# A change to a kernel

A Trainium2 kernel in raw Bass. Each change is traced through the code before it is run; then its result is given, and at the end why.

## The inputs

From the reference program:

~~~python
D_MODEL = 1024
BATCH = 1
SEQ = 1024
DEPTH = 1
GRID_W = 64
N_MIXERS = 3
HEAD_DIM = 64
D_FF = 4 * D_MODEL
D_PLE = 256
NA_HEADS = D_MODEL // HEAD_DIM
NA_KH_MAX = 8
NA_KW = 16
GQA_HEADS = D_MODEL // HEAD_DIM
GQA_KV_HEADS = GQA_HEADS // 4
GQA_GROUP = GQA_HEADS // GQA_KV_HEADS
Q_BLOCK = 128
ROPE_THETA = 10000.0
ML_HEADS = 8
ML_DV = D_MODEL // ML_HEADS
ML_DQK = ML_DV // 2
ML_CHUNK = 64
N_A = (DEPTH + N_MIXERS - 1) // N_MIXERS
N_B = (DEPTH + N_MIXERS - 2) // N_MIXERS
N_C = DEPTH // N_MIXERS
DN_ALPHA = (2 * DEPTH) ** 0.25
DN_BETA = (8 * DEPTH) ** -0.25
EPS = 1e-6
kernel_name = 'hybrid_natten_gqa_mlstm_encoder'
~~~

The reference program's inputs, by name, type and shape:

~~~text
x: float32 [1, 1024, 1024]
p: float32 [1, 1, 1024, 256]
na_w_qkv: float32 [1, 1024, 3072]
na_rpb: float32 [1, 16, 15, 31]
na_w_o: float32 [1, 1024, 1024]
gq_w_qkv: float32 [0, 1024, 1536]
gq_q_norm: float32 [0, 64]
gq_k_norm: float32 [0, 64]
gq_w_o: float32 [0, 1024, 1024]
ml_w_in: float32 [0, 1024, 3104]
ml_b_gates: float32 [0, 32]
ml_norm_g: float32 [0, 1024]
ml_w_o: float32 [0, 1024, 1024]
ln1_g: float32 [1, 1024]
ln1_b: float32 [1, 1024]
w_ff1: float32 [1, 1024, 4096]
w_ff2: float32 [1, 4096, 1024]
ln2_g: float32 [1, 1024]
ln2_b: float32 [1, 1024]
w_ple_gate: float32 [1, 1024, 1024]
w_ple_proj: float32 [1, 256, 1024]
~~~

## The kernel

This version passes the check below. Parts that the changes do not touch are left out, as marked.

~~~python
from contextlib import ExitStack
import numpy as np
import concourse.bass as bass
from concourse import mybir
P = 128
D = 1024
T = 1024
HEAD = 64
HEADS = D // HEAD
PAIRS = HEADS // 2
GRID_W = 64
ROWS = T // GRID_W
KH, KW = 8, 16
GC = 8
GROUPS = T // P
KC = D // P
HALF = 512
# ... lines 18 to 33 left out
GROUP_MMS = KC * len(PASSES)
FILL = 6 * GROUP_MMS
FILL_STEPS = STEPS - 1
EVAC_STEP = [(GROUP_MMS * (gi + 1) - 1) * FILL_STEPS // FILL + 1 for gi in range(6)]
# ... lines 38 to 59 left out
def build_program(nc, x, p, w_qkv, rpb, w_o, ln1_g, ln1_b, w_ff1, w_ff2, ln2_g, ln2_b, w_gate, w_proj, mask, out):
    with ExitStack() as ctx:
        S = Shared()
        S.raw = ctx.enter_context(nc.sbuf_tensor("weight_raw", [P, 4, D], F32))
        S.ident = ctx.enter_context(nc.sbuf_tensor("identity", [P, P], F32))
        S.act = [ctx.enter_context(nc.sbuf_tensor(f"act_T_{n}", [P, KC, T], F32R)) for n in ("hi", "lo")]
        S.ps = [ctx.enter_context(nc.psum_tensor(f"bank{i}", [P, HALF], F32)) for i in range(8)]
        S.oT = nc.dram_tensor("attention_T", [PAIRS, P, T], F32).ap()
        S.rpb_rows = nc.dram_tensor("rpb_rows", [GC, HEADS, DR, 3 * GC], F32).ap()
        S.rpb_stored = ctx.enter_context(nc.semaphore("rpb_rows_stored"))
        S.raw_in, S.wo_in, S.ff_in = ([ctx.enter_context(nc.semaphore(f"{n}_raw_in{i}")) for i in range(4)]
                                      for n in ("qkv", "w_o", "mlp"))
        S.x1 = nc.dram_tensor("x_after_attention", [GROUPS, P, D], F32).ap()
# ... lines 73 to 83 left out
def transpose_input(nc, S, x, w_qkv, rpb):
    with ExitStack() as ctx:
# ... lines 86 to 95 left out
        def _(sp):
            for g in range(GROUPS):
                sp.dma_start(xin[:, g, :], token_tile(x, g)).then_inc(x_in[g], 16)
                if g in (1, 3, 5):
                    kind = g // 2
                    sp.dma_start(S.raw[:, kind, :].rearrange("p (k n) -> p k n", k=KC),
# ... lines 102 to 123 left out
        def dest(part, g, q):
            return S.act[part][:, 4 * q:4 * q + 4, g * P:(g + 1) * P]
# ... lines 126 to 128 left out
        def _(act):
            for n, (g, q) in enumerate(tiles):
                act.wait_ge(turned, n + 1)
                nc.scalar.activation(dest(0, g, q), tile(n), ACT.Copy).then_inc(hi_done, 1)
            for kind in (V_, K_):
                act.wait_ge(S.raw_in[kind], 16)
                nc.scalar.activation(S.w[0][:, kind, :, :], S.raw[:, kind, :].rearrange("p (k n) -> p k n", k=KC),
                                     ACT.Copy).then_inc(S.w_hi, 1)
        @block.vector
        def _(dve):
            for n, (g, q) in enumerate(tiles):
                dve.wait_ge(hi_done, n + 1)
                nc.vector.tensor_tensor(dest(1, g, q), tile(n), dest(0, g, q).bitcast(F32),
                                        ALU.subtract).then_inc(lo_done, 1)
            for kind in (V_, K_):
                dve.wait_ge(S.w_hi, kind + 1)
                nc.vector.tensor_tensor(S.w[1][:, kind, :, :], S.raw[:, kind, :].rearrange("p (k n) -> p k n", k=KC),
                                        S.w[0][:, kind, :, :].bitcast(F32), ALU.subtract).then_inc(S.w_lo, 1)
# ... lines 147 to 149 left out
def attention(nc, S, w_qkv, mask, w_o):
    with ExitStack() as ctx:
        def sb(name, shape, dt=F32):
            return ctx.enter_context(nc.sbuf_tensor(name, shape, dt))
        def sem(name):
            return ctx.enter_context(nc.semaphore(name))
        q_st = sb("q_hi_lo", [P, 2, 2, T], F32R)
        k_st = [sb(f"k_{n}_twice", [P, 2, 2, T], F32R) for n in ("hi", "lo")]
        v_T = sb("v_T", [P, T])
        v_cat = sb("v_hi_lo", [P, 2, GROUPS, 2, 2, HEAD], F32R)
        bias_in = sb("bias_in", [P, 2, ROWS, 3 * GC])
        bias_inner = sb("bias_inner", [P, 2, NB])
        bias_full = sb("bias_full", [P, 2, NB])
        col_mask = sb("column_mask", [P, NB])
        score = sb("negated_scores", [P, 2, NB])
        nmax = sb("negated_max", [P, 4])
        total = sb("exp_total", [P, 4])
        recip = sb("total_reciprocal", [P, 4])
        spare = sb("spare", [P, 1])
        prob = sb("probabilities", [P, 4, NB])
        pT = [sb(f"prob_T_{n}", [P, 4, NB], F32R) for n in ("hi", "lo")]
        o_low = sb("out_low_part", [P, 2, HALF])
        o_st = sb("out_T", [P, T])
        proj_full = sem("proj_full")
        proj_free = sem("proj_free")
        proj_hi = sem("proj_hi_done")
        bias_loaded = [sem(f"bias_loaded{h}") for h in range(2)]
        mask_loaded = sem("mask_loaded")
        bias_reset = sem("bias_reset")
        bias_ready = sem("bias_ready")
        score_full = sem("score_full")
        score_done = sem("score_done")
# ... lines 182 to 187 stand in the diff
        turned = sem("tile_turned")
        turned_hi = sem("tile_hi_done")
        turned_lo = sem("tile_lo_done")
        pv_done = sem("pv_done")
        low_done = sem("out_low_done")
        out_done = sem("out_done")
        out_stored = sem("out_stored")
        block = ctx.enter_context(nc.Block())
        w, w_hi, w_lo = S.w, S.w_hi, S.w_lo
        proj_ps, score_ps, tile_ps, out_ps = S.ps[0:2], S.ps[2:4], S.ps[4:6], S.ps[6:8]
        Q_SCALE = HEAD ** -0.5
        def pT_part(buf, g, first, count):
            slot = (g + first) % 4
            base = buf[:, slot, (1 - first) * P:(2 - first) * P]
            return bass.AP(base.tensor, base.offset, [list(base.ap[0]), [NB - P, count], [1, P]])
# ... lines 203 to 209 left out
        def _(sp):
            def value(v):
                return in_register(sp, v)
            def load_w(kind, offset):
                sp.dma_start(S.raw[:, kind, :].rearrange("p (k n) -> p k n", k=KC),
                             qkv_chunk(w_qkv, kind, offset)).then_inc(S.raw_in[kind], 16)
            def load_bias(h, offset, built):
                built = value(built)
                for qr in range(ROWS):
                    r0 = min(max(qr - KH // 2, 0), ROWS - KH)
                    start = value(offset + (r0 - qr + KH - 1) * 3 * GC)
                    if qr == 0:
                        sp.wait_ge(bias_ready, built)
# ... lines 223 to 228 stand in the diff
            sp.wait_ge(S.rpb_stored, 16 * GC)
            sp.sem_inc(bias_ready, 2)
            for h in range(2):
                load_bias(h, h * DR * 3 * GC, 2)
            for kind in range(3):
# ... lines 234 to 239 stand in the diff
                if loads:
                    column = value(j * P + 2 * P)
                    for kind in range(3):
                        split = value(3 * j + (3 + kind + 1))
# ... lines 244 to 251 stand in the diff
            pairs_loop(sp, body)
            sp.wait_ge(w_lo, 3 * PAIRS)
            for n in range(4):
                load_rows(sp, S, n, w_o, n * P).then_inc(S.wo_in[n], 16)
            sp.wait_ge(out_stored, 16 * (PAIRS + 1))
        @block.gpsimd
        def _(pool):
            nc.gpsimd.memset(bias_in[:, :, :, :], MASKED).then_inc(bias_reset, 1)
            pool.wait_ge(mask_loaded, 16)
            def split(slot, kind, count):
                pool.wait_ge(w_hi, count)
                nc.gpsimd.tensor_tensor(w[1][:, slot, :, :], S.raw[:, kind, :].rearrange("p (k n) -> p k n", k=KC),
                                        w[0][:, slot, :, :].bitcast(F32), ALU.subtract).then_inc(w_lo, 1)
            def build_bias(h, loads):
                pool.wait_ge(bias_loaded[h], loads)
                src = bias_in[:, h, :, :].rearrange("p r (d c) -> p d r c", d=3)
                shape = dict(d=3, r=ROWS)
                nc.gpsimd.tensor_tensor(bias_inner[:, h, :].rearrange("p (d r c) -> p d r c", **shape), src,
                                        col_mask[:, :].rearrange("p (d r c) -> p d r c", **shape), ALU.add)
                nc.gpsimd.tensor_copy(bias_full[:, h, :].rearrange("p (d r c) -> p d r c", **shape), src)\
                    .then_inc(bias_ready, 1)
            for h in range(2):
                build_bias(h, 16 * ROWS)
            split(0, Q_, 3)
            split(1, V_, 4)
            def body(j, par, more, loads):
                if more:
                    split((par + 1 + K_) % 2, K_, 3 * j + (3 + K_ + 1))
                    split((par + 1 + Q_) % 2, Q_, 3 * j + (3 + Q_ + 1))
                    pool.wait_ge(score_done, UNITS * j + (GROUPS + 2))
                    build_bias(0, 16 * ROWS * j + 2 * 16 * ROWS)
                if loads:
                    split(par % 2, V_, 3 * j + (6 + V_ + 1))
                if more:
                    pool.wait_ge(score_done, UNITS * j + (UNITS + 2))
                    build_bias(1, 16 * ROWS * j + 2 * 16 * ROWS)
            pairs_loop(pool, body)
        @block.scalar
        def _(act):
            def split(slot, kind, loads):
                act.wait_ge(S.raw_in[kind], loads)
                nc.scalar.activation(w[0][:, slot, :, :], S.raw[:, kind, :].rearrange("p (k n) -> p k n", k=KC),
                                     ACT.Copy).then_inc(w_hi, 1)
            def evac(par, jn, gi):
                kind, t = gi // 2, gi % 2
                if kind == V_:
                    return
                act.wait_ge(proj_full, 6 * jn + (gi + 1))
                dst = q_st if kind == Q_ else k_st[0]
                for h in range(2):
# ... lines 302 to 313 stand in the diff
                                     proj_ps[t][:, :].rearrange("p (g h d) -> p g h d", g=4, h=2),
                                     ACT.Copy).then_inc(v_hi, 1)
            def turned_tile(j, u):
                g = u % GROUPS
                act.wait_ge(turned, UNITS * j + (u + 1))
                act.wait_ge(pv_done, UNITS * j + (u + 1))
                for first, count in runs_of(g):
                    at = first - blocks_of(g)[0]
                    last = nc.scalar.activation(pT_part(pT[0], g, first, count),
                                                tile_ps[u % 2][:, at * P:(at + count) * P].rearrange(
                                                    "p (b q) -> p b q", b=count), ACT.Copy)
# ... lines 325 to 332 left out
            def out_low(j, h, b):
                act.wait_ge(pv_done, UNITS * j + (GROUPS * h + (5 if b == 0 else 8) + 3))
                act.wait_ge(out_done, 4 * j + (2 * h + b + 1))
                nc.scalar.activation(o_low[0:HEAD, b, :], out_ps[b][HEAD:P, :], ACT.Copy).then_inc(low_done, 1)
            act.sem_inc(exp_done, 2)
            act.wait_ge(proj_full, 2)
            split(0, Q_, 16)
            for t in range(2):
# ... lines 341 to 347 stand in the diff
            def body(j, par, more, loads):
                for s in range(STEPS + 1):
                    if 3 <= s < UNITS + 3:
                        turned_tile(j, s - 3)
                    for h, b in out_evac_at(s):
                        out_low(j, h, b)
                    if more and s in EVAC_STEP:
                        evac(1 - par, j + 1, EVAC_STEP.index(s))
                    if more and s - 1 in V_TURN_STEP:
                        turned_v(1 - par, j + 1, V_TURN_STEP.index(s - 1))
                    if s < UNITS:
# ... lines 359 to 366 stand in the diff
                        act.wait_ge(proj_full, 6 * j + (6 + 2))
                        split((par + 1 + Q_) % 2, Q_, 16 * j + 32)
                    if loads and s == EVAC_STEP[3] + 1:
                        act.wait_ge(proj_full, 6 * j + (6 + 4))
                        split(par % 2, V_, 16 * j + 48)
            pairs_loop(act, body)
        @block.vector
        def _(dve):
            def evac(par, jn, gi):
                kind, t = gi // 2, gi % 2
                cols = slice(t * HALF, (t + 1) * HALF)
                src = proj_ps[gi % 2]
                if kind == V_:
                    dve.wait_ge(proj_full, 6 * jn + (gi + 1))
                    nc.vector.tensor_copy(v_T[:, cols], src[:, :]).then_inc(proj_free, 1)
                    return
                dve.wait_ge(proj_hi, 8 * jn + (2 * (gi - 2) + 2))
                low, high = slice(0, HEAD), slice(HEAD, P)
                if kind == Q_:
                    for own, other, h in ((low, high, 0), (high, low, 1)):
                        last = nc.vector.scalar_tensor_tensor(
                            out=q_st[other, par, h, cols], in0=src[own, :], scalar=Q_SCALE,
                            in1=q_st[own, par, h, cols].bitcast(F32), op0=ALU.mult, op1=ALU.subtract)
                    last.then_inc(proj_free, 1)
                    return
                for own, h in ((low, 0), (high, 1)):
# ... lines 393 to 404 stand in the diff
                nc.vector.tensor_tensor(dst[:, :, :, 1, :], proj_ps[t][:, :].rearrange("p (g h d) -> p g h d", g=4, h=2),
                                        dst[:, :, :, 0, :].bitcast(F32), ALU.subtract).then_inc(v_lo, 1)
            def turned_tile(j, u):
                dve.wait_ge(turned_hi, UNITS * j + (u + 1))
                g = u % GROUPS
                for first, count in runs_of(g):
                    at = first - blocks_of(g)[0]
                    last = nc.vector.tensor_tensor(
                        pT_part(pT[1], g, first, count),
                        tile_ps[u % 2][:, at * P:(at + count) * P].rearrange("p (b q) -> p b q", b=count),
                        pT_part(pT[0], g, first, count).bitcast(F32), ALU.subtract)
                last.then_inc(turned_lo, 1)
            def add_bias(j, u):
# ... lines 418 to 428 left out
                nc.vector.tensor_tensor_reduce(out=score[:, u % 2, 0:n], in0=score_ps[u % 2][:, 0:n], in1=table,
                                               scale=-1.0, scalar=3e38, op0=ALU.add, op1=ALU.min,
                                               accum_out=nmax[:, u % 4:u % 4 + 1]).then_inc(score_done, 1)
            def normalise(j, u):
# ... lines 433 to 436 left out
                nc.vector.tensor_scalar(prob[:, u % 4, 0:n], prob[:, u % 4, 0:n], recip[:, u % 4:u % 4 + 1], None,
                                        ALU.mult).then_inc(prob_ready, 1)
            def out_sum(j, h, b):
# ... lines 440 to 442 left out
                nc.vector.tensor_tensor(o_st[HEAD * h:HEAD * (h + 1), b * HALF:(b + 1) * HALF],
                                        out_ps[b][0:HEAD, :], o_low[0:HEAD, b, :], ALU.add).then_inc(out_done, 1)
            for credit, n in ((proj_free, 2), (score_done, 2), (turned_lo, 2), (out_done, 2)):
                dve.sem_inc(credit, n)
            for gi in (0, 1):
                evac(0, 0, gi)
            for t in range(2):
# ... lines 450 to 457 stand in the diff
                        normalise(j, s - 1)
                    if 3 <= s < UNITS + 3:
                        turned_tile(j, s - 3)
                    for h, b in out_evac_at(s):
                        out_sum(j, h, b)
                    if more and s in EVAC_STEP:
                        evac(1 - par, j + 1, EVAC_STEP.index(s))
                    if more and s - 1 in V_TURN_STEP:
# ... lines 466 to 473 stand in the diff
            def project(par, jn, first, last):
                for m in range(first, last):
                    gi, i = divmod(m, GROUP_MMS)
                    kind, t = gi // 2, gi % 2
                    k, (wp, ap) = i // len(PASSES), PASSES[i % len(PASSES)]
                    if i == 0:
                        if t == 0:
                            pe.wait_ge(w_lo, 3 * jn + (kind + 1))
                        pe.wait_ge(proj_free, 6 * jn + (gi + 1))
                        if kind == K_:
                            pe.wait_ge(v_lo, 2 * jn + (t + 1))
                    mm = nc.tensor.matmul(proj_ps[gi % 2][:, :], w[wp][:, (par + kind) % 2, k, :],
                                          S.act[ap][:, k, t * HALF:(t + 1) * HALF],
# ... lines 487 to 489 left out
            def turn_v(jn, t):
                pe.wait_ge(proj_free, 6 * jn + (t + 1 + 2))
                for i in range(4):
                    mm = nc.tensor.transpose(proj_ps[t][:, i * P:(i + 1) * P],
                                             v_T[:, t * HALF + i * P:t * HALF + (i + 1) * P], S.ident[:, :])
# ... lines 495 to 498 left out
                for i in range(len(blocks_of(u % GROUPS))):
                    mm = nc.tensor.transpose(tile_ps[u % 2][:, i * P:(i + 1) * P],
                                             prob[:, u % 4, i * P:(i + 1) * P], S.ident[:, :])
                mm.then_inc(turned, 1)
            def scores(par, j, u):
                h, g = u // GROUPS, u % GROUPS
                keys = blocks_of(g)
# ... lines 506 to 511 stand in the diff
                                          k_st[part][:, par, h, cols], start=(part == 0), stop=(part == 1))
                mm.then_inc(score_full, 1)
            def weigh_v(par, j, h, k):
                u = GROUPS * h + min(k + 1, GROUPS - 1)
                pe.wait_ge(turned_lo, UNITS * j + (u + 1 + 2))
                if k == 0:
                    if h == 0:
# ... lines 519 to 523 left out
                for b in range(2):
# ... lines 525 to 527 left out
                    for part in range(2):
                        at = mine[0] - (k - 1)
                        mm = nc.tensor.matmul(
                            out_ps[b][:, (mine[0] - 4 * b) * P:(mine[-1] + 1 - 4 * b) * P],
                            v_cat[:, par, k, h, :, :].rearrange("p a d -> p (a d)"),
                            pT[part][:, k % 4, at * P:(at + len(mine)) * P],
                            start=(part == 0 and k == (0 if b == 0 else 3)),
                            stop=(part == 1 and k == (4 if b == 0 else 7)), skip_group_check=True)
# ... lines 536 to 541 left out
            def body(j, par, more, loads):
                for s in range(STEPS):
                    if more and s < FILL_STEPS:
# ... lines 545 to 549 left out
                    if more and s in V_TURN_STEP:
                        turn_v(j + 1, V_TURN_STEP.index(s))
# ... lines 552 to 554 left out
def load_rows(sp, S, slot, a, row, rows=1, cols=D, column=0):
    width = a.shape[-1]
    src = bass.AP(a.tensor, a.offset + row * width + column, [[width, P], [P * width, rows], [1, cols]])
    return sp.dma_start(S.raw[:, slot, :].rearrange("p (k n) -> p k n", k=rows), src)
def broadcast_row(a):
    return bass.AP(a.tensor, a.offset, [[0, P], [1, D]])
LN_STEPS = 6
def layer_norm_start(nc, dve, row, stats, mv, chain, at):
    for h in range(2):
        nc.vector.bn_stats(stats[:, h, :], row[:, h * HALF:(h + 1) * HALF]).then_inc(chain, 1)
    dve.wait_ge(chain, at + 2)
    nc.vector.memset(mv[:, 5:6], 0.0)
# ... lines 567 to 578 stand in the diff
            return ctx.enter_context(nc.sbuf_tensor(name, shape, dt))
        def sem(name):
            return ctx.enter_context(nc.semaphore(name))
        wo = [sb(f"w_o_{n}", [P, KC, D], F32R) for n in ("hi", "lo")]
        o_raw = sb("attention_tile", [P, 2, KC, P])
        o_part = [sb(f"attention_tile_{n}", [P, 2, KC, P], F32R) for n in ("hi", "lo")]
        xin = sb("x_tile", [P, 2, D])
        x1 = sb("x1_tile", [P, 2, D])
        gain, shift = sb("ln1_gain", [P, D]), sb("ln1_shift", [P, D])
        stats, mv = sb("ln1_stats", [P, 2, 2, 6]), sb("ln1_mean_var", [P, 2, 8])
        ln_in = sem("ln1_in")
        o_in = [sem(f"attention_tile_in{i}") for i in range(2)]
        x_in = [sem(f"x_tile_in{i}") for i in range(2)]
        wo_hi = sem("w_o_hi_done")
        wo_lo = sem("w_o_lo_done")
        o_hi = sem("attention_hi_done")
        o_lo = sem("attention_lo_done")
        y_full = sem("y_full")
# ... lines 597 to 603 stand in the diff
        turned_hi = sem("x1_T_hi_done")
        turned_lo = sem("x1_T_lo_done")
        block = ctx.enter_context(nc.Block())
        def x1_T_tile(par, q):
            return S.ps[4 + 2 * par + q][:, :].rearrange("p (i t) -> p i t", i=4)
        def tiles_loop(eng, body):
            body(0, 0, 0)
            with eng.Fori(0, GROUPS // 2 - 1) as it:
# ... lines 612 to 615 left out
        def _(sp):
            def value(v):
                return in_register(sp, v)
            def load(t, par):
                place, split, read = value(t * P), value(t + 1), value(2 * t + 2)
                place_x = value(t * (GC * D))
# ... lines 622 to 633 left out
            sp.dma_start(gain[:, :], broadcast_row(ln_g)).then_inc(ln_in, 16)
            sp.dma_start(shift[:, :], broadcast_row(ln_b)).then_inc(ln_in, 16)
            def store(t, par):
                place, ready = value(t * (P * D)), value(t + 1)
                sp.wait_ge(x1_ready, ready)
                sp.dma_start(bass.AP(S.x1.tensor, place, [[D, P], [1, D]]), x1[:, par, :]).then_inc(x1_stored[par], 16)
# ... lines 640 to 651 left out
            tiles_loop(sp, body)
            for i in range(2):
                sp.wait_ge(x1_stored[i], 16 * (GROUPS // 2 + 1))
        @block.gpsimd
        def _(pool):
            pool.sem_inc(o_lo, 2)
            def split(t, par):
                pool.wait_ge(o_hi, t + 1)
# ... lines 660 to 671 stand in the diff
            def split(t, par, nth):
                act.wait_ge(o_in[par], 16 * nth + 16)
                act.wait_ge(y_full, 2 * t + 2)
                nc.scalar.activation(o_part[0][:, par, :, :], o_raw[:, par, :, :], ACT.Copy).then_inc(o_hi, 1)
            def turned_tile(t, par):
                for q in range(2):
                    act.wait_ge(turned, 2 * t + (q + 1))
                    nc.scalar.activation(S.act[0][:, 4 * q:4 * q + 4, bass.ds(t * P, P)], x1_T_tile(par, q),
                                         ACT.Copy).then_inc(turned_hi, 1)
            for n in range(KC):
# ... lines 682 to 684 left out
                nc.scalar.activation(wo[0][:, n, :], S.raw[:, n % 4, :], ACT.Copy).then_inc(wo_hi, 1)
            def body(t, par, nth):
                if not (isinstance(t, int) and t == GROUPS - 1):
                    split(t + 1, 1 - par, nth + par)
                act.wait_ge(chain, LN_STEPS * t + 4)
                nc.scalar.activation(mv[:, par, 3:4], mv[:, par, 2:3], ACT.Sqrt).then_inc(deviation, 1)
# ... lines 691 to 696 left out
        def _(dve):
            for credit, n in ((y_free, 4), (turned_lo, 4)):
                dve.sem_inc(credit, n)
            for n in range(KC):
                dve.wait_ge(wo_hi, n + 1)
                nc.vector.tensor_tensor(wo[1][:, n, :], S.raw[:, n % 4, :], wo[0][:, n, :].bitcast(F32),
                                        ALU.subtract).then_inc(wo_lo, 1)
            dve.wait_ge(ln_in, 32)
            def body(t, par, nth):
                row = x1[:, par, :]
                dve.wait_ge(x_in[par], 16 * nth + 16)
                dve.wait_ge(x1_stored[par], 16 * nth + 16)
                for h in range(2):
                    cols = slice(h * HALF, (h + 1) * HALF)
                    dve.wait_ge(y_full, 2 * t + (h + 1 + 4))
                    nc.vector.scalar_tensor_tensor(out=row[:, cols], in0=xin[:, par, cols], scalar=ALPHA,
                                                   in1=S.ps[2 * par + h][:, :], op0=ALU.mult, op1=ALU.add)\
# ... lines 714 to 721 stand in the diff
                    turned_tile(t, par)
            def turned_tile(t, par):
                for q in range(2):
                    dve.wait_ge(turned_hi, 2 * t + (q + 1))
                    nc.vector.tensor_tensor(S.act[1][:, 4 * q:4 * q + 4, bass.ds(t * P, P)], x1_T_tile(par, q),
                                            S.act[0][:, 4 * q:4 * q + 4, bass.ds(t * P, P)].bitcast(F32),
                                            ALU.subtract).then_inc(turned_lo, 1)
            tiles_loop(dve, body)
        @block.tensor
        def _(pe):
            pe.sem_inc(y_full, 4)
            def turn(t, par):
                pe.wait_ge(x1_ready, t + 1)
                for q in range(2):
                    pe.wait_ge(turned_lo, 2 * t + (q + 1))
                    for i in range(4):
                        k = 4 * q + i
                        mm = nc.tensor.transpose(S.ps[4 + 2 * par + q][:, i * P:(i + 1) * P],
                                                 x1[:, par, k * P:(k + 1) * P], S.ident[:, :])
                    mm.then_inc(turned, 1)
            def body(t, par, nth):
# ... lines 743 to 746 left out
                for k in range(KC):
                    if first:
                        pe.wait_ge(wo_lo, k + 1)
                    for h in range(2):
                        for n, (wp, ap) in enumerate(PASSES):
                            mm = nc.tensor.matmul(S.ps[2 * par + h][:, :], o_part[ap][:, par, k, :],
                                                  wo[wp][:, k, h * HALF:(h + 1) * HALF],
# ... lines 754 to 761 left out
BLOCK_CHUNKS = 4
BLOCKS = FF // (BLOCK_CHUNKS * P)
PC = PLE // P
def load_gate(sp, S, w_gate, half, i):
    load_rows(sp, S, i, w_gate, 2 * i * P, 2, HALF, half * HALF).then_inc(S.ff_in[i], 16)
def mlp(nc, S, p, w_ff1, w_ff2, ln_g, ln_b, w_gate, w_proj, out):
    with ExitStack() as ctx:
        def sb(name, shape, dt=F32):
            return ctx.enter_context(nc.sbuf_tensor(name, shape, dt))
        def sem(name):
            return ctx.enter_context(nc.semaphore(name))
        y = sb("y", [P, GROUPS, D])
        hid = [sb(f"hidden_T_{n}", [P, BLOCK_CHUNKS, T], F32R) for n in ("hi", "lo")]
        wb = [sb(f"w_ff2_{n}", [P, BLOCK_CHUNKS, D], F32R) for n in ("hi", "lo")]
        w1 = [sb(f"w_ff1_{n}", [P, 2, KC, P], F32R) for n in ("hi", "lo")]
        gated = sb("gated", [P, 2, HALF])
        relu = sb("relu", [P, 2, HALF])
        stats, mv = sb("ln2_stats", [P, 2, 2, 6]), sb("ln2_mean_var", [P, 2, 8])
# ... lines 780 to 791 left out
        ff1_full = sem("ff1_full")
        relu_done = sem("relu_done")
        square = sem("square_done")
        hid_hi = sem("hidden_hi_done")
        hid_lo = sem("hidden_lo_done")
        ff2_full = sem("ff2_full")
        y_added = sem("y_added")
# ... lines 799 to 805 stand in the diff
        W_BLOCK = 2 + 8
        GROUPS1 = 2 * BLOCK_CHUNKS
        TILES2 = 2 * GROUPS
        def blocks_loop(eng, body):
            with eng.Fori(0, BLOCKS - 1) as b:
                body(b, False)
            body(BLOCKS - 1, True)
        @block.sync
        def _(sp):
            def value(v):
                return in_register(sp, v)
            def load_ff1(c, column):
                src = bass.AP(w_ff1.tensor, column, [[FF, P], [P * FF, KC], [1, P]])
                sp.dma_start(S.raw[:, c, :].rearrange("p (k n) -> p k n", k=KC), src).then_inc(S.ff_in[c], 16)
# ... lines 820 to 822 left out
            for n in range(2):
                sp.wait_ge(w_lo, 2 + n + 1)
                for i in range(4):
                    sp.dma_start(S.raw[:, 2 + n, i * PLE:(i + 1) * PLE], token_tile(p, 4 * n + i))\
                      .then_inc(S.ff_in[2 + n], 16)
            for t in range(GROUPS):
                sp.dma_start(y[:, t, :], S.x1[t]).then_inc(y_in[t], 16)
# ... lines 830 to 838 left out
            def body(b, last):
                row = value(b * (BLOCK_CHUNKS * P * D))
                for c in range(BLOCK_CHUNKS):
                    place = value(row + c * P * D)
                    split = value(8 * b + (c + 4 + 7))
                    sp.wait_ge(w_lo, split)
                    sp.dma_start(S.raw[:, c, :], bass.AP(w_ff2.tensor, place, [[D, P], [1, D]]))\
                      .then_inc(S.ff_in[c], 16)
                if last:
                    for c, a in ((0, ln_g), (1, ln_b)):
                        sp.wait_ge(w_lo, 8 * BLOCKS + c + 7)
                        sp.dma_start(S.raw[:, c, :], broadcast_row(a)).then_inc(ln_in, 16)
                    return
                for c in range(BLOCK_CHUNKS):
                    place = value(b * (BLOCK_CHUNKS * P) + (BLOCK_CHUNKS + c) * P)
                    split = value(8 * b + (8 + c + 7))
# ... lines 855 to 857 left out
            for t in range(GROUPS):
                sp.wait_ge(out_ready, t + 1)
                sp.dma_start(token_tile(out, t), y[:, t, :]).then_inc(out_stored, 16)
            sp.wait_ge(out_stored, 16 * GROUPS)
        EARLY = [(i, lambda part, i=i: wb[part][:, i, :]) for i in range(4)]
        EARLY += [(i, lambda part, i=i: hid[part][:, PC + i, :]) for i in range(PC)]
# ... lines 864 to 866 left out
        def block_target(part, i):
            kind, c = IN_BLOCK[i]
            return (w1[part][:, c % 2, :, :].rearrange("p k n -> p (k n)") if kind == "ff1" else wb[part][:, c, :])
        @block.gpsimd
        def _(pool):
            def low(dst, hi, slot, count):
                pool.wait_ge(w_hi, count)
                nc.gpsimd.tensor_tensor(dst, S.raw[:, slot, :], hi.bitcast(F32), ALU.subtract).then_inc(w_lo, 1)
            pool.wait_ge(w_lo, W_BLOCK)
            for c in range(2):
                low(block_target(1, 6 + c), block_target(0, 6 + c), c, W_BLOCK + c + 1)
            def body(b, last):
                for i in range(GROUPS1 + 1):
                    for s, after in enumerate(SPLIT_AFTER):
# ... lines 881 to 890 stand in the diff
                act.wait_ge(S.ff_in[slot], loads)
                nc.scalar.activation(dst, S.raw[:, slot, :], ACT.Copy).then_inc(w_hi, 1)
            P_LOADS = (16, 16, 64, 64)
            for i in range(4):
                high(EARLY[i][1](0), i, 16)
            for i in range(PC):
                high(EARLY[4 + i][1](0), i, 32)
            for n in range(4):
                act.wait_ge(p_turned, n + 1)
                nc.scalar.activation(hid[0][:, n % 2, (n // 2) * HALF:(n // 2 + 1) * HALF], S.ps[4 + n][:, :],
                                     ACT.Copy).then_inc(p_hi, 1)
# ... lines 902 to 915 left out
            def body(b, last):
                for i in range(GROUPS1 + 1):
                    for s, after in enumerate(SPLIT_AFTER):
                        if after == i and not (last and s >= 6):
# ... lines 920 to 922 left out
                            loads = {0: 4, 1: 5}[0 if kind == "ff1" else 1] + (2 if c >= 4 else 0)
                            slot = c % 4
                            high(block_target(0, s), slot, 32 * b + (P_LOADS[slot] + 16 * (loads - 1)))
                    if i < GROUPS1:
# ... lines 927 to 930 left out
                        nc.scalar.activation(hid[0][:, i // 2, (i % 2) * HALF:(i % 2 + 1) * HALF], relu[:, i % 2, :],
                                             ACT.Copy).then_inc(hid_hi, 1)
            blocks_loop(act, body)
            for t in range(GROUPS):
                act.wait_ge(chain, LN_STEPS * t + 4)
                nc.scalar.activation(mv[:, t % 2, 3:4], mv[:, t % 2, 2:3], ACT.Sqrt).then_inc(deviation, 1)
        @block.vector
        def _(dve):
            for credit, n in ((gate_done, 2), (hid_lo, 4), (y_added, 4)):
                dve.sem_inc(credit, n)
            def low(m):
                slot, dst = EARLY[m]
                dve.wait_ge(w_hi, m + 1)
                nc.vector.tensor_tensor(dst(1), S.raw[:, slot, :], dst(0).bitcast(F32), ALU.subtract).then_inc(w_lo, 1)
            for m in range(6):
                low(m)
            for n in range(4):
                dve.wait_ge(p_hi, n + 1)
                cols = slice((n // 2) * HALF, (n // 2 + 1) * HALF)
                nc.vector.tensor_tensor(hid[1][:, n % 2, cols], S.ps[4 + n][:, :], hid[0][:, n % 2, cols].bitcast(F32),
                                        ALU.subtract).then_inc(p_lo, 1)
            for u in range(2 * GROUPS):
                half, t = divmod(u, GROUPS)
                cols = slice(half * HALF, (half + 1) * HALF)
                dve.wait_ge(sigmoid, u + 1)
                dve.wait_ge(ple_full, u + 1)
                nc.vector.tensor_tensor(gated[:, u % 2, :], gated[:, u % 2, :], S.ps[2 + u % 2][:, :], ALU.mult)\
# ... lines 958 to 960 left out
                nc.vector.scalar_tensor_tensor(out=y[:, t, cols], in0=y[:, t, cols], scalar=ALPHA,
                                               in1=gated[:, u % 2, :], op0=ALU.mult, op1=ALU.add)\
# ... lines 963 to 966 left out
            def body(b, last):
                for i in range(GROUPS1):
                    dve.wait_ge(relu_done, GROUPS1 * b + (i + 1))
                    nc.vector.tensor_tensor(relu[:, i % 2, :], relu[:, i % 2, :], relu[:, i % 2, :], ALU.mult)\
                        .then_inc(square, 1)
                    dve.wait_ge(hid_hi, GROUPS1 * b + (i + 1))
                    cols = slice((i % 2) * HALF, (i % 2 + 1) * HALF)
                    nc.vector.tensor_tensor(hid[1][:, i // 2, cols], relu[:, i % 2, :],
                                            hid[0][:, i // 2, cols].bitcast(F32), ALU.subtract).then_inc(hid_lo, 1)
                for n in range(TILES2):
                    t, h = divmod(n, 2)
                    cols = slice(h * HALF, (h + 1) * HALF)
                    dve.wait_ge(ff2_full, TILES2 * b + (n + 1))
                    nc.vector.tensor_tensor(y[:, t, cols], y[:, t, cols], S.ps[4 + n % 4][:, :], ALU.add)\
                        .then_inc(y_added, 1)
                    if last and h == 1:
                        if t == 0:
# ... lines 984 to 992 stand in the diff
            pe.sem_inc(ff1_full, 4)
            def gate_columns(part, k):
                return wb[part][:, k // 2, (k % 2) * HALF:(k % 2 + 1) * HALF]
            def gate(u):
                half, t = divmod(u, GROUPS)
                pe.wait_ge(gate_done, u + 1)
                for k in range(KC):
# ... lines 1000 to 1008 left out
            def turn_p(n):
                c, th = n % 2, n // 2
                pe.wait_ge(S.ff_in[2 + th], 16 + 64)
                for i in range(4):
                    mm = nc.tensor.transpose(S.ps[4 + n][:, i * P:(i + 1) * P],
                                             S.raw[:, 2 + th, i * PLE + c * P:i * PLE + (c + 1) * P], S.ident[:, :])
                mm.then_inc(p_turned, 1)
            def embed(u):
                half, t = divmod(u, GROUPS)
                for k in range(PC):
                    for n, (wp, ap) in enumerate(PASSES):
                        mm = nc.tensor.matmul(S.ps[2 + u % 2][:, :], hid[ap][:, k, t * P:(t + 1) * P],
                                              hid[wp][:, PC + k, half * HALF:(half + 1) * HALF],
# ... lines 1022 to 1034 left out
            def body(b, last):
                for i in range(GROUPS1):
# ... lines 1037 to 1040 left out
                    for k in range(KC):
                        for n, (wp, ap) in enumerate(PASSES):
                            mm = nc.tensor.matmul(S.ps[i % 4][:, :], w1[wp][:, c % 2, k, :],
                                                  S.act[ap][:, k, th * HALF:(th + 1) * HALF],
                                                  start=(k == 0 and n == 0), stop=(k == KC - 1 and n == 2))
                    mm.then_inc(ff1_full, 1)
                for n in range(TILES2):
# ... lines 1048 to 1053 left out
                    for k in range(BLOCK_CHUNKS):
                        for i, (wp, ap) in enumerate(PASSES):
                            mm = nc.tensor.matmul(S.ps[4 + n % 4][:, :], hid[ap][:, k, t * P:(t + 1) * P],
                                                  wb[wp][:, k, h * HALF:(h + 1) * HALF],
# ... lines 1058 to 1080 left out
~~~

## The check

Each version is built for the chip and then run in the instruction-level simulator with its race detector on. The run must end, and the outputs must be finite and agree with the reference within bounds. A version can fail by a data race, a semaphore race, a deadlock, NaN or inf, wrong values, a read of memory that it has not written, or a refusal by the build. The simulator fills memory that was never written with NaN and refuses most reads of bytes that still belong to an earlier tile.

## Change 1, to the kernel above

~~~diff
--- before.py
+++ after.py
@@ -182,6 +182,7 @@
         exp_done = sem("exp_done")
         recip_done = sem("recip_done")
         prob_ready = sem("prob_ready")
+        k_doubled = sem("k_doubled")
         v_turned = sem("v_turned")
         v_hi = sem("v_hi_done")
         v_lo = sem("v_lo_done")
@@ -223,6 +224,15 @@
                     src = bass.AP(S.rpb_rows.tensor, start, [[HEADS * DR * 3 * GC, GC], [1, KH * 3 * GC]])
                     sp.dma_start(bias_in[qr * GC:(qr + 1) * GC, h, r0:r0 + KH, :].rearrange("p r w -> p (r w)"), src)\
                       .then_inc(bias_loaded[h], 16)
+            def k_twice(par, jn):
+                written = value(6 * jn + (4 + 2))
+                for h in range(2):
+                    own, other = slice(HEAD * h, HEAD * (h + 1)), slice(HEAD * (1 - h), HEAD * (2 - h))
+                    for part in range(2):
+                        if h == 0 and part == 0:
+                            sp.wait_ge(proj_free, written)
+                        sp.dma_start(k_st[part][other, par, h, :].bitcast(F32),
+                                     k_st[part][own, par, h, :].bitcast(F32)).then_inc(k_doubled, 16)
             sp.sem_inc(out_stored, 16)
             sp.dma_start(col_mask[:, :], mask).then_inc(mask_loaded, 16)
             sp.wait_ge(bias_reset, 1)
@@ -234,6 +244,7 @@
                 sp.wait_ge(w_hi, kind + 1)
                 sp.wait_ge(w_lo, kind + 1)
                 load_w(kind, P)
+            k_twice(0, 0)
             for h in range(2):
                 load_bias(h, (2 + h) * DR * 3 * GC, h + 1 + 2)
             def body(j, par, more, loads):
@@ -244,8 +255,11 @@
                         sp.wait_ge(w_hi, split)
                         sp.wait_ge(w_lo, split)
                         load_w(kind, column)
-                    for h in range(2):
+                for h in range(2):
+                    if loads:
                         load_bias(h, j * (2 * DR * 3 * GC) + (4 + h) * DR * 3 * GC, 2 * j + (2 + h + 1 + 2))
+                    if more and h == 0:
+                        k_twice(1 - par, j + 1)
                 place, summed = value(j * (P * T)), value(4 * j + (4 + 2))
                 sp.wait_ge(out_done, summed)
                 sp.dma_start(bass.AP(S.oT.tensor, place, [[T, P], [1, T]]), o_st[:, :]).then_inc(out_stored, 16)
@@ -302,12 +316,6 @@
                     rows = slice(HEAD * h, HEAD * (h + 1))
                     nc.scalar.activation(dst[rows, par, h, t * HALF:(t + 1) * HALF], proj_ps[gi % 2][rows, :],
                                          ACT.Copy, scale=Q_SCALE if kind == Q_ else 1.0).then_inc(proj_hi, 1)
-            def k_twice(par, jn, t):
-                cols = slice(t * HALF, (t + 1) * HALF)
-                act.wait_ge(proj_hi, 8 * jn + (2 * t + 2))
-                for h in range(2):
-                    own, other = slice(HEAD * h, HEAD * (h + 1)), slice(HEAD * (1 - h), HEAD * (2 - h))
-                    nc.scalar.activation(k_st[0][other, par, h, cols], k_st[0][own, par, h, cols].bitcast(F32), ACT.Copy)
             def turned_v(par, jn, t):
                 act.wait_ge(v_turned, 2 * jn + (t + 1))
                 nc.scalar.activation(v_cat[:, par, 4 * t:4 * t + 4, :, 0, :],
@@ -341,7 +349,6 @@
                 turned_v(0, 0, t)
             for gi in (2, 3):
                 evac(0, 0, gi)
-                k_twice(0, 0, gi - 2)
             split(1, V_, 32)
             for gi in (4, 5):
                 evac(0, 0, gi)
@@ -359,8 +366,6 @@
                         softmax_exp(j, s)
                     if not more:
                         continue
-                    if s in EVAC_STEP[2:4]:
-                        k_twice(1 - par, j + 1, EVAC_STEP.index(s) - 2)
                     if s == 1:
                         split((par + 1 + K_) % 2, K_, 16 * j + 32)
                     if s == EVAC_STEP[1]:
@@ -393,12 +398,6 @@
                     last = nc.vector.tensor_tensor(k_st[1][own, par, h, cols], src[own, :],
                                                    k_st[0][own, par, h, cols].bitcast(F32), ALU.subtract)
                 last.then_inc(proj_free, 1)
-            def k_twice(par, jn, t):
-                cols = slice(t * HALF, (t + 1) * HALF)
-                dve.wait_ge(proj_free, 6 * jn + (2 + t + 1 + 2))
-                for h in range(2):
-                    own, other = slice(HEAD * h, HEAD * (h + 1)), slice(HEAD * (1 - h), HEAD * (2 - h))
-                    nc.vector.tensor_copy(k_st[1][other, par, h, cols], k_st[1][own, par, h, cols].bitcast(F32))
             def turned_v(par, jn, t):
                 dve.wait_ge(v_hi, 2 * jn + (t + 1))
                 dst = v_cat[:, par, 4 * t:4 * t + 4, :, :, :]
@@ -450,8 +449,6 @@
                 turned_v(0, 0, t)
             for gi in range(2, 6):
                 evac(0, 0, gi)
-                if gi < 4:
-                    k_twice(0, 0, gi - 2)
             def body(j, par, more, loads):
                 for s in range(STEPS + 1):
                     if 1 <= s <= UNITS:
@@ -466,8 +463,6 @@
                         turned_v(1 - par, j + 1, V_TURN_STEP.index(s - 1))
                     if s < UNITS:
                         add_bias(j, s)
-                    if more and s in EVAC_STEP[2:4]:
-                        k_twice(1 - par, j + 1, EVAC_STEP.index(s) - 2)
             pairs_loop(dve, body)
         @block.tensor
         def _(pe):
@@ -506,6 +501,7 @@
                 cols = slice((g + keys[0]) * P, (g + keys[-1] + 1) * P)
                 if u == 0:
                     pe.wait_ge(proj_free, 6 * j + (6 + 2))
+                    pe.wait_ge(k_doubled, 64 * j + 64)
                 pe.wait_ge(score_done, UNITS * j + (u + 1))
                 for part in range(2):
                     mm = nc.tensor.matmul(score_ps[u % 2][:, 0:P * len(keys)], q_st[:, par, h, g * P:(g + 1) * P],
@@ -567,12 +563,13 @@
     nc.vector.bn_aggr(mv[:, 0:2], stats[:, :, :]).then_inc(chain, 1)
     dve.wait_ge(chain, at + 3)
     nc.vector.tensor_scalar_add(mv[:, 2:3], mv[:, 1:2], EPS).then_inc(chain, 1)
-def layer_norm_finish(nc, dve, row, mv, gain, chain, at):
+def layer_norm_finish(nc, dve, row, mv, gain, shift, chain, at, deviation, count):
+    nc.vector.scalar_tensor_tensor(out=row, in0=row, scalar=mv[:, 0:1], in1=gain, op0=ALU.subtract, op1=ALU.mult)\
+        .then_inc(chain, 1)
+    dve.wait_ge(deviation, count)
     nc.vector.reciprocal(mv[:, 4:5], mv[:, 3:4]).then_inc(chain, 1)
-    dve.wait_ge(chain, at + 5)
-    nc.vector.tensor_scalar(row, row, mv[:, 0:1], mv[:, 4:5], ALU.subtract, ALU.mult).then_inc(chain, 1)
     dve.wait_ge(chain, at + 6)
-    return nc.vector.tensor_tensor(row, row, gain, ALU.mult)
+    return nc.vector.scalar_tensor_tensor(out=row, in0=row, scalar=mv[:, 4:5], in1=shift, op0=ALU.mult, op1=ALU.add)
 def output_projection(nc, S, x, w_o, ln_g, ln_b, w_gate):
     with ExitStack() as ctx:
         def sb(name, shape, dt=F32):
@@ -597,7 +594,6 @@
         y_free = sem("y_free")
         chain = sem("ln1_chain")
         deviation = sem("ln1_deviation")
-        scaled = sem("ln1_scaled")
         x1_ready = sem("x1_ready")
         x1_stored = [sem(f"x1_stored{i}") for i in range(2)]
         turned = sem("x1_turned")
@@ -660,12 +656,9 @@
                 nc.gpsimd.tensor_tensor(o_part[1][:, par, :, :], o_raw[:, par, :, :],
                                         o_part[0][:, par, :, :].bitcast(F32), ALU.subtract).then_inc(o_lo, 1)
             split(0, 0)
-            pool.wait_ge(ln_in, 32)
             def body(t, par, nth):
                 if not (isinstance(t, int) and t == GROUPS - 1):
                     split(t + 1, 1 - par)
-                pool.wait_ge(scaled, t + 1)
-                nc.gpsimd.tensor_tensor(x1[:, par, :], x1[:, par, :], shift[:, :], ALU.add).then_inc(x1_ready, 1)
             tiles_loop(pool, body)
         @block.scalar
         def _(act):
@@ -714,8 +707,8 @@
                         .then_inc(y_free, 1)
                 dve.wait_ge(y_free, 2 * t + (2 + 4))
                 layer_norm_start(nc, dve, row, stats[:, par], mv[:, par], chain, LN_STEPS * t)
-                dve.wait_ge(deviation, t + 1)
-                layer_norm_finish(nc, dve, row, mv[:, par], gain[:, :], chain, LN_STEPS * t).then_inc(scaled, 1)
+                layer_norm_finish(nc, dve, row, mv[:, par], gain[:, :], shift[:, :], chain, LN_STEPS * t,
+                                  deviation, t + 1).then_inc(x1_ready, 1)
                 if not (isinstance(t, int) and t == 0):
                     turned_tile(t - 1, 1 - par)
                 if isinstance(t, int) and t == GROUPS - 1:
@@ -799,7 +792,6 @@
         ln_in = sem("ln2_in")
         chain = sem("ln2_chain")
         deviation = sem("ln2_deviation")
-        scaled = sem("ln2_scaled")
         out_ready = sem("out_ready")
         out_stored = sem("out_stored_final")
         block = ctx.enter_context(nc.Block())
@@ -881,10 +873,6 @@
                         if after == i and not (last and s >= 6):
                             low(block_target(1, s), block_target(0, s), IN_BLOCK[s][1] % 4, 8 * b + (W_BLOCK + 2 + s + 1))
             blocks_loop(pool, body)
-            pool.wait_ge(ln_in, 32)
-            for t in range(GROUPS):
-                pool.wait_ge(scaled, t + 1)
-                nc.gpsimd.tensor_tensor(y[:, t, :], y[:, t, :], S.raw[:, 1, :], ALU.add).then_inc(out_ready, 1)
         @block.scalar
         def _(act):
             def high(dst, slot, loads):
@@ -984,9 +972,8 @@
                             dve.wait_ge(ln_in, 32)
                         dve.wait_ge(y_added, TILES2 * b + (n + 1 + 4))
                         layer_norm_start(nc, dve, y[:, t, :], stats[:, t % 2], mv[:, t % 2], chain, LN_STEPS * t)
-                        dve.wait_ge(deviation, t + 1)
-                        layer_norm_finish(nc, dve, y[:, t, :], mv[:, t % 2], S.raw[:, 0, :], chain, LN_STEPS * t)\
-                            .then_inc(scaled, 1)
+                        layer_norm_finish(nc, dve, y[:, t, :], mv[:, t % 2], S.raw[:, 0, :], S.raw[:, 1, :], chain,
+                                          LN_STEPS * t, deviation, t + 1).then_inc(out_ready, 1)
             blocks_loop(dve, body)
         @block.tensor
         def _(pe):
~~~

### Trace

1. Hunks in order.
 - Attention gains semaphore `k_doubled`.
 - SP gains `k_twice(par, jn)`: one wait on `proj_free`, then four SBUF-to-SBUF DMAs of `k_st[part]`, each +16.
 - SP calls it once in the prologue. In the body it sits between the two `load_bias` calls, under `more`.
 - ACT and DVE lose their `k_twice` copies and the waits inside them.
 - PE gains `pe.wait_ge(k_doubled, 64 * j + 64)` at `u == 0`.
 - `layer_norm_finish` becomes stt, wait on `deviation`, reciprocal, wait, stt, and takes `shift`.
 - `scaled` goes from both phases. Pool loses its `shift` adds. DVE now increments `x1_ready` and `out_ready`.

2. What does the SP wait cover? `kind = gi // 2`, and `for kind in (V_, K_)` with `w_hi, kind + 1` gives V 0, K 1, Q 2. The K groups are therefore gi 2 and 3. `proj_free` starts at 2, and each DVE evac adds 1. After gi 0..3 of pair 0 it is 6, which equals `6 * jn + (4 + 2)`. For pair 1 it is 2+6+4 = 12, again equal; for pair 7, 48. So the low part of K is complete over both column halves. `k_st[0]` is written by ACT with `proj_hi`, two per group. DVE waits `8 * jn + (2 * (gi - 2) + 2)`, which is 2 then 4 for pair 0, before its subtraction, so `proj_free` carries ACT's writes too. Only the second of the two subtractions increments; the Trainium skill's page on TensorE calls the ACT and DVE queues strict FIFO, so the first is done as well.

3. Do the DMAs name the right rows? For h=0, own is rows 0..63 and other is 64..127; for h=1 the reverse. Each is [64, 1024] fp32, 4 KiB per partition, with both sides viewed as F32. The removed copies wrote the same destinations column half by column half. The skill's DMA page says a float32r destination always casts, which SP may not do; with `.bitcast(F32)` on both sides there is no cast. The bytes were already rounded when ACT and DVE wrote F32R, so a byte copy keeps the values. Whether the builder checks the view under which a float32r matmul operand was last written is not stated by the Trainium skill; this stays a small residual risk.

4. Can the PE read a half before it lands? Four DMAs give 64 per pair, and the PE waits 64, 128, ..., 512. The DMA page warns that two DMAs sharing a semaphore can satisfy an intermediate count. Here the wait asks for the full sum of all four. Can pair j+1's increments help pair j's wait? They need `proj_free` at 6(j+1)+6, hence the K projection of j+1. The fill is spread over `FILL_STEPS` of body j. gi 2 and 3 are the third and fourth of six groups, well after unit 0's scores of pair j in that in-order stream. The wait for pair j has passed by then.

5. Can a DMA overwrite K still being read? Pair jn uses the same `par` as jn-2. Its K projection is issued in body jn-1, after every score matmul of body jn-2. The tensor page says matmuls start and complete in program order, and `proj_full`, `proj_hi`, `proj_free` carry that to SP. Conversely, may evac of jn+2 overwrite a DMA source? It follows projections in body jn+1, after the PE's `k_doubled` wait for jn. Evac itself writes only own rows, so nothing else writes the other rows.

6. Does blocking SP close a cycle? Prologue: the two first bias loads and the three `load_w(kind, P)` are issued before `k_twice(0, 0)`. Pair 0's K evac needs `w_lo` 2, V turning and `v_lo`, none of which depends on SP's later lines. Raw V at count 32 for `split(1, V_, 32)` is already issued. Q of pair 0 needs Pool's `build_bias`, whose loads precede too. The two `load_bias` calls after `k_twice` feed pair 1.

7. Body 0: SP waits for the splits of pair 1 (w counts 4, 5, 6), then `load_bias` h=0 waits `bias_ready` 5, which Pool gives after `score_done` 10 (unit 7 of pair 0). Next is `proj_free` 12, from evacs of gi 2 and 3 in body 0. No K projection of pair 1 needs a later SP transfer, because its weights came in the prologue. `load_bias` h=1 then waits `bias_ready` 6, from the end of the units. A middle body, j=3, repeats this: the previous store waits `out_done` 4*2+6 = 14, meaning 12 real sums of pairs 0..2, and those do not need K of pair 4. At j=6 `loads` is false and `more` true, so only `k_twice` for pair 7 runs. At j=7 neither runs. PE's unit 0 of pair 7 gets 512. No cycle.

8. Did the removed copies hold an order for someone else? ACT's `proj_hi` self-wait and DVE's `proj_free` self-wait guarded only those copies. PE's older `proj_free` 6j+8 stays for Q, and the new wait covers the doubled rows. Nothing else in the printed lines used the copies.

9. Layer norm arithmetic: (row − mean)·gain, then ·(1/deviation) + shift. That equals the former product and sum up to rounding. Operands are SBUF fp32, with [P,1] pointer scalars and all operands starting at partition 0, so the quadrant warning on the Vector page does not apply.

10. Chain counts: bn_stats +1, +2; bn_aggr +3; add +4; first stt +5; reciprocal +6; that is `LN_STEPS = 6`. The first stt reads `mv[:, 0:1]`, and `dve.wait_ge(chain, at + 3)` already followed bn_aggr. It overwrites `row` after `at + 2` closed both reads. ACT waits 6t+4 and reads `mv[:, 2:3]`; the stt reaching +5 earlier cannot hide a missing +4, since DVE is in order. The reciprocal waits `deviation` t+1. The final stt reads `row` and `mv[:, 4:5]`, and `at + 6` covers both; this is the same-engine read the Vector page warns about, and the wait is there. For t=7, the counts are 46 for ACT and 48 for the final stt.

11. Is `mv[:, 4:5]` overwritten while still read? Two tiles later in MLP, the reciprocal comes behind the next tile's chain waits, on an in-order engine. In the projection `x1_stored[par]` also stands between.

12. `shift` readiness: projection DVE has `dve.wait_ge(ln_in, 32)`, both broadcasts. In MLP the same wait at `t == 0` covers `S.raw[:, 0, :]` and `S.raw[:, 1, :]`.

13. Pool's removed `scaled` wait: did it also protect `o_part[1]`? Split t' follows `o_hi` t'+1, and ACT waited `y_full` 2t'+2. With credit 4 that means tiles up to t'-2 are complete, the previous users of that slot. It closes without `scaled`. `x1_ready` t+1 for SP and PE, and `out_ready` t+1, now come once per tile from the DVE's last write; for the last tile, 8. The earlier x1 reuse is still guarded by `x1_stored` and `turned_hi`. Pool adds are gone, so no second writer remains.

14. Forecast: no fault stands. The riskiest new access is PE's read of the DMA-written K halves, closed by `pe.wait_ge(k_doubled, 64 * j + 64)` against four increments of 16. What remains is the builder's unseen view of F32-written float32r bytes and the omitted loop helpers. A pass is expected.

Verdict before the run: it passes the check (chance of passing: 88 in 100).

### Result

The version passed the check.

## Why change 1 passed

A near version failed with a data race:

~~~text
RaceCondition: Serialization hazard (Pool instruction with Q7 core 4 writing SBUF partitions 64-79 then Pool instruction with Q7 core 0 writing SBUF partitions 64-79): the earlier instruction is Pool instruction #17 and engine Pool is only synchronized with Pool instructions through #9 when the current instruction issues; two Q7 cores both reading, or both writing, the same 16 SBUF partitions at the same time can corrupt data and hang the Pool engine (seen on trn2 hardware). Make the Pool engine wait for the earlier instruction's completion before it issues the current one.
Earlier instruction:
[cut]
~~~

From that version to this one (the hunks that bear on the fault; one other is left out):

~~~diff
--- before.py
+++ after.py
@@ -226,7 +225,16 @@
                     sp.dma_start(bias_in[qr * GC:(qr + 1) * GC, h, r0:r0 + KH, :].rearrange("p r w -> p (r w)"), src)\
                       .then_inc(bias_loaded[h], 16)
+            def k_twice(par, jn):
+                written = value(6 * jn + (4 + 2))
+                for h in range(2):
+                    own, other = slice(HEAD * h, HEAD * (h + 1)), slice(HEAD * (1 - h), HEAD * (2 - h))
+                    for part in range(2):
+                        if h == 0 and part == 0:
+                            sp.wait_ge(proj_free, written)
+                        sp.dma_start(k_st[part][other, par, h, :].bitcast(F32),
+                                     k_st[part][own, par, h, :].bitcast(F32)).then_inc(k_doubled, 16)
             sp.sem_inc(out_stored, 16)
             sp.dma_start(col_mask[:, :], mask).then_inc(mask_loaded, 16)
-            sp.wait_ge(bias_reset, 2)
+            sp.wait_ge(bias_reset, 1)
             sp.wait_ge(S.rpb_stored, 16 * GC)
             sp.sem_inc(bias_ready, 2)
@@ -237,4 +245,5 @@
                 sp.wait_ge(w_lo, kind + 1)
                 load_w(kind, P)
+            k_twice(0, 0)
             for h in range(2):
                 load_bias(h, (2 + h) * DR * 3 * GC, h + 1 + 2)
@@ -247,6 +256,9 @@
                         sp.wait_ge(w_lo, split)
                         load_w(kind, column)
-                    for h in range(2):
+                for h in range(2):
+                    if loads:
                         load_bias(h, j * (2 * DR * 3 * GC) + (4 + h) * DR * 3 * GC, 2 * j + (2 + h + 1 + 2))
+                    if more and h == 0:
+                        k_twice(1 - par, j + 1)
                 place, summed = value(j * (P * T)), value(4 * j + (4 + 2))
                 sp.wait_ge(out_done, summed)
@@ -259,7 +271,5 @@
         @block.gpsimd
         def _(pool):
-            nc.gpsimd.memset(pool_spare[:, :], 0.0).then_inc(bias_reset, 1)
             nc.gpsimd.memset(bias_in[:, :, :, :], MASKED).then_inc(bias_reset, 1)
-            pool.wait_ge(bias_reset, 2)
             pool.wait_ge(mask_loaded, 16)
             def split(slot, kind, count):
@@ -275,19 +285,8 @@
                 nc.gpsimd.tensor_copy(bias_full[:, h, :].rearrange("p (d r c) -> p d r c", **shape), src)\
                     .then_inc(bias_ready, 1)
-            def k_twice(par, jn, t):
-                cols = slice(t * HALF, (t + 1) * HALF)
-                pool.wait_ge(proj_free, 6 * jn + (2 + t + 1 + 2))
-                nc.gpsimd.tensor_tensor(pool_spare[:, :], pool_spare[:, :], pool_spare[:, :], ALU.add)
-                for h in range(2):
-                    own, other = slice(HEAD * h, HEAD * (h + 1)), slice(HEAD * (1 - h), HEAD * (2 - h))
-                    for part in range(2):
-                        nc.gpsimd.tensor_copy(k_st[part][other, par, h, cols],
-                                              k_st[part][own, par, h, cols].bitcast(F32)).then_inc(k_doubled, 1)
             for h in range(2):
                 build_bias(h, 16 * ROWS)
             split(0, Q_, 3)
             split(1, V_, 4)
-            for t in range(2):
-                k_twice(0, 0, t)
             def body(j, par, more, loads):
                 if more:
@@ -296,9 +295,7 @@
                     pool.wait_ge(score_done, UNITS * j + (GROUPS + 2))
                     build_bias(0, 16 * ROWS * j + 2 * 16 * ROWS)
-                    k_twice(1 - par, j + 1, 0)
                 if loads:
                     split(par % 2, V_, 3 * j + (6 + V_ + 1))
                 if more:
-                    k_twice(1 - par, j + 1, 1)
                     pool.wait_ge(score_done, UNITS * j + (UNITS + 2))
                     build_bias(1, 16 * ROWS * j + 2 * 16 * ROWS)
@@ -505,5 +502,5 @@
                 if u == 0:
                     pe.wait_ge(proj_free, 6 * j + (6 + 2))
-                    pe.wait_ge(k_doubled, 8 * j + 8)
+                    pe.wait_ge(k_doubled, 64 * j + 64)
                 pe.wait_ge(score_done, UNITS * j + (u + 1))
                 for part in range(2):
~~~

The riskiest place is how the rows of `k_st` that the PE reads at `u == 0` get filled: the copy crosses from one 64-partition half to the other. This version does it with SP DMAs. They start after `sp.wait_ge(proj_free, written)`, with 6, 12, ..., 48, so both parts of K are complete. The PE waits `64 * j + 64`, the full sum of four increments of 16.

The near version made the copy with `nc.gpsimd.tensor_copy(k_st[part][other, par, h, cols],` on Pool. A Pool instruction's Q7 cores are counted from the operand's start partition. A write to `other` = 64..127 puts core 0 on partitions 64-79; a full-height instruction puts core 4 there. Those are the two writers in the message, with Pool synchronized only through #9 while #17 was the earlier one. The later one is a `k_twice` copy with h=0, the only Pool write among the differing lines that starts at partition 64. The message's body is cut, so which full-height instruction #17 is cannot be read. `k_twice` waits only on `proj_free`, and the `pool_spare` `tensor_tensor` just before its copies increments no semaphore, so no wait on it is possible before the first copy.

The counting shows in the message, which puts core 0 on partitions 64-79; the GPSIMD page does not state it, but says that consecutive Pool instructions are no barrier between cores. With the copies on DMA, the attention Pool instructions printed all start at partition 0, so each core keeps its own 16 partitions.

The trace in hindsight. Steps 2 to 5 decide it: `proj_free` 6 to 48 before the DMAs, `k_doubled` 64 to 512 before the scores. Recounted, both hold. Step 10's six `chain` increments per tile and 46 and 48 at t=7 hold too. 

Step 3's doubt, whether the builder accepts a matmul operand last written through an F32 view, is settled for these SBUF-to-SBUF DMAs, for build and simulator, by the pass; a chip run is not run. Steps 4, 6 and 7 lean on helpers not printed in full, such as `pairs_loop` and the lines around `project`. The Q7 core hazard was not raised; this version has no half-height Pool copy to raise it.

To carry over. When a copy between partition halves is placed on Pool, check each operand's start partition against earlier Pool instructions on the same partitions, and look for a wait on their completion. When it is moved to DMAs, check that the reader waits for the sum of all their increments.
